# A change to a kernel

A Trainium2 kernel in raw Bass. Each change is traced through the code before it is run; then its result is given, and at the end why.

## The inputs

From the reference program:

~~~python
D_MODEL = 1024
BATCH = 1
SEQ = 256
DEPTH = 2
HEAD_DIM = 64
N_HEADS = D_MODEL // HEAD_DIM
N_HEADS_A = N_HEADS // 2
N_KV_A = N_HEADS_A // 4
N_HEADS_B = N_HEADS - N_HEADS_A
D_FF = 4 * D_MODEL
GRID_W = 64
AXIAL_THETA = 10000.0
ROPE_THETA = 500000.0
ROPE_DIM = HEAD_DIM // 4
BLOCK_Q = 128
DILATED_PATTERNS = ((128, 1), (512, 4), (2048, 16))
NORM_EPS = 1e-6
NEG_INF = -1e30
QA_W = N_HEADS_A * HEAD_DIM
KVA_W = N_KV_A * HEAD_DIM
QB_W = N_HEADS_B * HEAD_DIM
IN_W = QA_W + 2 * KVA_W + 3 * QB_W
MIX_W = QA_W + QB_W
D_MIX = D_MODEL
A_HEADS = (3 * D_MIX) // (8 * HEAD_DIM)
A_WIDTH = A_HEADS * HEAD_DIM
IDX_HEADS = 4
IDX_DIM = HEAD_DIM
DSA_TOPK_MAX = 256
B_HEADS = D_MIX // (4 * HEAD_DIM)
B_QK_DIM = HEAD_DIM // 2
B_WIDTH = B_HEADS * HEAD_DIM
SUBLN_EPS = 1e-5
C_HEADS = A_HEADS
C_WIDTH = C_HEADS * HEAD_DIM
MOBA_BLOCK = 256
MOBA_TOPK = 3
ROPE_FRACTION = 4
MAX_POS_OFFSET = 1024
Q_BLOCK = 128
MOBA_Q_BLOCK = 32
D_FF_2 = 2816
N_EXPERTS = 8
TOP_K_EXPERTS = 2
def setup_inputs(seed=0):
    out = dict(first_inputs(seed))
    for name, value in second_inputs(seed + 1).items():
        if name != "x":
            out[name + "_2"] = value
    return out
def setup_inputs(seed=0):
    import zlib
    import numpy as np
    out = dict(_drawn_inputs(seed))
    spreads = {}
    factors = {'q_norm': 4.516,
     'k_norm': 4.526,
     'out_norm_a': 2.868,
     'out_norm_b': 3.338,
     'diff_lambda_2': 8.0,
     'diff_subln_2': 8.0,
     'b_ada_2': 2.916,
     'g_attn_2': 8.0,
     'g_ffn_2': 7.713,
     'g_final_2': 5.496}
    for name, (base, spread) in spreads.items():
        noise = np.random.default_rng([zlib.crc32(name.encode()), seed]).standard_normal(out[name].shape)
        drawn = base * np.exp(spread * noise) if base else spread * noise
        out[name] = __import__('jax').numpy.asarray(drawn.astype(out[name].dtype))
    for name, factor in factors.items():
        out[name] = (out[name] * factor).astype(out[name].dtype)
    return out
~~~

## The kernel

This version passes the check below. Parts that the changes do not touch are left out, as marked.

~~~python
# ... lines 1 to 4 stand in the diff
F32 = mybir.dt.float32
F32R = mybir.dt.float32r
I32 = mybir.dt.int32
ALU = mybir.AluOpType
ACT = mybir.ActivationFunctionType
AX = mybir.AxisListType
P = 128
D = 1024
SEQ = 256
TT = SEQ // P
KC = D // P
DEPTH = 2
HD = 64
HA, KVA, HB = 8, 2, 8
QA1, KA1, VA1 = 0, HA * HD, (HA + KVA) * HD
QB1 = VA1 + KVA * HD
KB1, VB1 = QB1 + HB * HD, QB1 + 2 * HB * HD
IN1 = VB1 + HB * HD
FF1 = 4 * D
A2, I2, B2, C2 = 6, 4, 4, 6
QA2 = 0
# ... lines 26 to 32 left out
VB2 = KB2 + B2 * HD
QC2 = VB2 + B2 * HD
KC2 = QC2 + C2 * HD
VC2 = KC2 + C2 * HD
# ... lines 37 to 39 left out
TOPK = SEQ // 4
# ... lines 41 to 47 left out
FREE_RAW, FREE_SPLIT, FREE_BANKS = 6, 4, 4
# ... lines 49 to 51 left out
COL = 512
# ... lines 53 to 155 left out
def build(nc, A, out):
    ctx = ExitStack()
    with ctx:
# ... lines 159 to 186 left out
        att = sb("att", [P, 4, 20, TT])
# ... lines 188 to 195 left out
        ident, ones, before, iota = k_("ident"), k_("ones"), k_("before"), k_("iota")
# ... lines 197 to 216 left out
        bank = [ctx.enter_context(nc.psum_tensor(f"bank{i}", [P, COL], F32)) for i in range(8)]
# ... lines 218 to 220 left out
        w_used = sem("w_used")
# ... lines 222 to 230 left out
        pge_done, ksq_done = sem("pge_done"), sem("ksq_done")
        xu_done, xp_done = sem("xu_done"), sem("xp_done")
        tab_done = sem("tab_done")
        rope_b_done, rope_q_done, rope_k_done = sem("rope_b_done"), sem("rope_q_done"), sem("rope_k_done")
        rope_i_done, rope_c_done, rope_a_done = sem("rope_i_done"), sem("rope_c_done"), sem("rope_a_done")
        qt_done, qte_done = sem("qt_done"), sem("qte_done")
        sc_done, mx_done, ex_done, nrm_done = sem("sc_done"), sem("mx_done"), sem("ex_done"), sem("nrm_done")
# ... lines 238 to 242 left out
        ix_done, ixe_done = sem("ix_done"), sem("ixe_done")
# ... lines 244 to 251 left out
        ye_done, st_done, ma_done = sem("ye_done"), sem("st_done"), sem("ma_done")
        moved = sem("moved")
        acc_zero, lgt_done, lge_done = sem("acc_zero"), sem("lgt_done"), sem("lge_done")
# ... lines 255 to 264 stand in the diff
        def tiles_in(l):
            return len(in_tiles(l))
        MOE = 2 * DEPTH - 1
# ... lines 268 to 281 left out
        A1, B1 = 4, 4
        N1, N2 = 8, 10
        UNITS = {l: N1 if l < DEPTH else N2 for l in LAYERS}
        UNIT0 = {l: sum(UNITS[m] for m in LAYERS if m < l) for l in LAYERS}
        ND = B2
        PAIR0 = {l: UNIT0[l] - ND * max(0, l - DEPTH) for l in LAYERS}
        SCALE, SCALE32 = HD ** -0.5, (HD // 2) ** -0.5
        def is_diff(l, u):
            return l >= DEPTH and u < ND
# ... lines 291 to 312 left out
        def y_chunk(l, u):
            if l < DEPTH:
                return 4 + u if u < B1 else u - B1
            return 5 + u - ND if u < ND + C2 // 2 else u - ND - C2 // 2
        TURNS1, TURNS2 = 7, 9
        TURN0 = {l: sum(TURNS1 if m < DEPTH else TURNS2 for m in LAYERS if m < l) for l in LAYERS}
        def turn_of(l, b):
            dup = IN2 - IN1
            if l < DEPTH:
                col = [QB1, QB1 + P, KB1, KB1 + P, QB1 + 2 * P, QB1 + 3 * P, KB1 + 2 * P, KB1 + 3 * P,
                       QA1, QA1 + P, QA1 + 2 * P, QA1 + 3 * P]
# ... lines 324 to 327 left out
            got += [[("prj", QC2 + P * i), ("prj", KC2 + P * i)] for i in range(3)]
            got += [[("prj", QA2), ("prj", QA2 + P)], [("prj", QA2 + 2 * P), ("dup", 0)]]
            return got[b]
        TURN_CHUNK2 = (0, 2, 3, 5, 7, 9, 11, 13, 15)
        def turn_chunk(l, b):
            return 2 * b if l < DEPTH else TURN_CHUNK2[b]
# ... lines 334 to 340 stand in the diff
        PGE0 = {l: FREE_BANKS + TT * sum(GROUPS1 if m < DEPTH else GROUPS2 for m in LAYERS if m < l) for l in LAYERS}
        ROOTS1, ROOTS2 = 2 * TT + 4, 2 * TT + 1
        ROOT0 = {l: sum(ROOTS1 if m < DEPTH else ROOTS2 for m in LAYERS if m < l) + (TT if l >= DEPTH else 0) for l in LAYERS}
# ... lines 344 to 349 left out
        def sp_set(s, u):
            return scr(X_SP + ((2 * u + s) % 4) * COL, COL, TT, SEQ)
        def pt_set(s):
            return scr(X_PT + s * COL, COL)
# ... lines 354 to 361 left out
        k_rows = h[:, :, 2 * P + HA * HD:2 * P + (HA + KVA) * HD]
# ... lines 363 to 396 left out
        def _(sp):
# ... lines 398 to 445 left out
            def ada_piece(l, k, n):
# ... lines 447 to 452 left out
                else:
                    src = A["w_ada_2"][l].rearrange("(k p) n -> p k n", p=P)
                    sp.dma_start(to.unsqueeze(1), src[:, bass.ds(k, 1), n * PIECE:(n + 1) * PIECE]).then_inc(ada_in[n], 16)
# ... lines 456 to 565 left out
        def _(pool):
            roots = [0]
            def root(o, n):
                roots[0] += 1
                pool.wait_ge(ms_done, roots[0])
                pool.tensor_tensor(stat[:, 2, o:o + n], stat[:, 1, o:o + n], half[:, 0:1].broadcast_to([P, n]), ALU.pow).then_inc(rstd_done, 1)
# ... lines 572 to 576 left out
            for l in range(DEPTH):
                pool.dma_start(qkg[:, l, 0, :], A["q_norm"][l:l + 1, :].broadcast_to([P, HD])).then_inc(v_in, 16)
                pool.dma_start(qkg[:, l, 1, :], A["k_norm"][l:l + 1, :].broadcast_to([P, HD])).then_inc(v_in, 16)
                pool.dma_start(subg[:, l, :], A["diff_subln_2"][l:l + 1, :].broadcast_to([P, HD])).then_inc(v_in, 16)
                pool.dma_start(lam[:, l, :], A["diff_lambda_2"][l:l + 1].rearrange("a b c -> a (b c)").broadcast_to([P, 4 * 32])
                             ).then_inc(v_in, 16)
            with nc.allow_non_contiguous_dma(reason="256 positions"):
                pool.dma_start(posi[:, :].unsqueeze(2), A["positions_2"].rearrange("a (t p) -> p t a", p=P)).then_inc(v_in, 16)
# ... lines 585 to 588 left out
            def lo_of(l, *ks):
                for k in ks:
                    lo(TILE0[l] + k, (SLOT0[l] + k) % RAW, width_of(l, k))
# ... lines 592 to 595 left out
            def gain_tables(l):
# ... lines 597 to 601 left out
                for i in range(2):
                    g = qkg[:, l, i, :]
                    pool.tensor_tensor(g_tables[:, 2 * i], cos, g.unsqueeze(1).broadcast_to([P, TT, HD]), ALU.mult)
# ... lines 605 to 612 left out
            for l in LAYERS:
                if l == 0:
                    norm_roots()
                if l != DEPTH:
                    lo_of(l, 0, 1)
                if l:
# ... lines 619 to 637 stand in the diff
                    ff_lo(l)
                norm_roots()
# ... lines 640 to 648 left out
                if l == DEPTH - 1:
                    lo_of(l + 1, 0, 1)
# ... lines 651 to 653 left out
        def _(dve):
# ... lines 655 to 689 left out
            def turn(gain, shift):
                m = turned[0]
                turned[0] += 1
                for k in range(KC):
# ... lines 694 to 697 left out
                    else:
                        dve.tensor_scalar(htf[:, k, :], src, gain(k), shift(k), ALU.mult, ALU.add).then_inc(tpe_done, 1)
# ... lines 700 to 732 left out
            dve.nop().then_inc(pge_done, FREE_BANKS)
# ... lines 734 to 802 left out
            for l in LAYERS:
                m = l % DEPTH
                U0, NU, T0 = UNIT0[l], UNITS[l], TILE0[l]
# ... lines 806 to 823 left out
                def masked_max(u):
                    for s in range(2):
                        j = 2 * u + s
                        dve.wait_ge(sc_done, 2 * (U0 + u) + s + 1)
                        if s == 0 and u >= 2:
                            dve.wait_ge(pta_t, U0 + u - 1)
                        if s == 1 and pairs_before(l, u - 1) > PAIR0[l]:
                            dve.wait_ge(ptb_t, pairs_before(l, u - 1))
                        for t in range(TT):
# ... lines 833 to 835 left out
                            if l < DEPTH and u >= B1:
                                a = 2 * (u - B1) + s
                                dve.tensor_scalar(to, src, nrq[:, a, t:t + 1], -TAKEN, ALU.mult, ALU.min, accum_out=least
                                                  ).then_inc(mx_done, 1)
                            else:
                                if l < DEPTH:
                                    mask = k_("dilated", TT, SEQ)
                                elif u < ND + C2 // 2:
# ... lines 844 to 846 left out
                                dve.tensor_tensor_reduce(to, src, mask[:, t], -SCALE32 if is_diff(l, u) else -SCALE, -TAKEN,
                                                         ALU.add, ALU.min, least).then_inc(mx_done, 1)
                def normalise(u):
                    r = att[:, 3, 2 * u:2 * u + 2, :]
                    dve.wait_ge(ex_done, 4 * (U0 + u + 1))
                    link(dve.reciprocal(r, att[:, 2, 2 * u:2 * u + 2, :]))
                    p0, p1 = sp_set(0, u), sp_set(1, u)
                    if is_diff(l, u):
                        link(dve.scalar_tensor_tensor(r[:, 1, :], r[:, 1, :], nlam[:, m:m + 1], att[:, 2, 2 * u, :],
                                                      ALU.mult, ALU.mult))
                        for t in range(TT):
                            dve.scalar_tensor_tensor(p0[:, t], p1[:, t], r[:, 1, t:t + 1], p0[:, t], ALU.mult, ALU.add
                                                     ).then_inc(nrm_done, 2)
                    else:
                        for s, p in enumerate((p0, p1)):
                            dve.tensor_tensor(p, p, r[:, s, :].unsqueeze(2).broadcast_to([P, TT, SEQ]), ALU.mult).then_inc(nrm_done, 2)
                def second_out(u):
                    k = pairs_before(l, u)
                    dve.wait_ge(ptb_t, k + 1)
                    dve.wait_ge(av_done, U0 + u)
                    dve.tensor_copy(pt_set(1), bank[PT[1]][:, :]).then_inc(ptb_done, 1)
                def y_low(u):
                    k, half_ = y_chunk(l, u), bank[OB][:, (u % 2) * SEQ:(u % 2 + 1) * SEQ]
                    dve.wait_ge(yh_done, pairs_before(l, u) + 1)
                    if l < DEPTH:
                        hi_, lo_ = (hid_hi, hid_lo) if u < B1 else (hT_hi, hT_lo)
                        dve.scalar_tensor_tensor(lo_[:, k % 4, :], half_, gcol[:, G_OUT + KC * m + k:G_OUT + KC * m + k + 1],
                                                 hi_[:, k % 4, :].bitcast(F32), ALU.mult, ALU.subtract).then_inc(yl_done, 1)
                    else:
                        dve.tensor_tensor(hT_lo[:, k, :], half_, hT_hi[:, k, :].bitcast(F32), ALU.subtract).then_inc(yl_done, 1)
                if l < DEPTH:
# ... lines 878 to 880 left out
                    dve.wait_ge(pge_done, PGE0[l] + 2 * TT)
                    pr = [k_("pr_cos", TT, 16), k_("pr_sin", TT, 16)]
                    rope_of(heads_of(QB1, 2 * HB, HD), 2 * HB, 8, *pr, *early(2 * HB * 16), rope_b_done)
                    def squares_of(rows, heads, o, eps_in, scale):
                        link(dve.tensor_reduce(stat[:, 0, o:o + TT * heads].rearrange("p (t h) -> p t h", t=TT),
                                               rows.rearrange("p t (h d) -> p t h d", h=heads), AX.X, ALU.add))
                        dve.tensor_scalar(stat[:, 1, o:o + TT * heads], stat[:, 0, o:o + TT * heads], scale, eps_in,
                                          ALU.mult, ALU.add).then_inc(ms_done, 1)
                        roots[0] += 1
                    def axial_parts(src, heads, i, tmp):
                        v, w = heads_of(src, heads, HD), tmp.rearrange("p t (h d) -> p t h d", h=heads)
                        for t in range(TT):
# ... lines 893 to 895 left out
                            for o, k in ((0, 16), (16, 0)):
                                s = s4[:, :, o:o + 16].unsqueeze(1).broadcast_to([P, heads, 2, 16])
                                mark(dve.tensor_tensor(w4[:, :, :, o:o + 16], v4[:, :, :, k:k + 16], s, ALU.mult))
                        settle()
                        link(dve.tensor_tensor(v, v, g_tables[:, 2 * i].unsqueeze(2).broadcast_to([P, TT, heads, HD]), ALU.mult))
                    def query_rows():
                        dve.wait_ge(pge_done, PGE0[l] + 3 * TT)
                        dve.wait_ge(ksq_done, 2 * TT * m + TT)
                        squares_of(q_rows, HA, 8, HD * EPS, 1.0)
                        dve.wait_ge(tab_done, m + 1)
                        axial_parts(QA1, HA, 0, q_rows)
                    def query_sum():
                        v, w = heads_of(QA1, HA, HD), q_rows.rearrange("p t (h d) -> p t h d", h=HA)
                        dve.tensor_tensor(v, v, w, ALU.add).then_inc(rope_q_done, 1)
                        dve.wait_ge(rstd_done, roots[0])
# ... lines 911 to 917 stand in the diff
                        v, w = heads_of(KA1, KVA, HD), k_rows.rearrange("p t (h d) -> p t h d", h=KVA)
                        link(dve.tensor_tensor(v, v, w, ALU.add))
                        dve.wait_ge(rstd_done, roots[0])
                        r = stat[:, 2, 24:24 + KVA * TT].rearrange("p (t i) -> p t i", t=TT).unsqueeze(3)
                        to = h[:, :, 0:2 * P].rearrange("p t (i d n) -> p t i d n", i=KVA, d=2)
                        for d in range(2):
                            ins = dve.tensor_tensor(to[:, :, :, d, :], v, r.broadcast_to([P, TT, KVA, HD]), ALU.mult)
# ... lines 925 to 928 left out
                    def part_mean(o):
                        dve.wait_ge(ys_done, parted[0] + 1)
                        parted[0] += 1
                        dve.tensor_scalar(stat[:, 1, o:o + TT], bank[5 if o == 2 else 2][:, 0:TT], 1.0 / (HA * HD), EPS, ALU.mult, ALU.add
                                          ).then_inc(ms_done, 1)
                        roots[0] += 1
                    def add_part(c, banks, o, used, last):
                        dve.wait_ge(w_used, FREE_SPLIT + T0 + tiles_in(l) + used + 1)
                        for t in range(TT):
                            at = x[:, t, c * COL:(c + 1) * COL]
                            ins = dve.scalar_tensor_tensor(at, bank[banks[t]][:, :], stat[:, 2, o + t:o + t + 1], at, ALU.mult, ALU.add)
                            if last:
# ... lines 941 to 968 stand in the diff
                    add_part(1, SC[0:2], 4, 3, True)
                else:
# ... lines 971 to 974 left out
                    dve.wait_ge(pge_done, PGE0[l] + TT)
                    rope_of(heads_of(QI2, I2 + 1, HD), I2 + 1, 8, *r64, *early((I2 + 1) * 16), None)
# ... lines 977 to 979 left out
                    dve.wait_ge(pge_done, PGE0[l] + 2 * TT)
                    rope_of(heads_of(QB2, 4 * B2, 32), 4 * B2, 4, *r32, *early(4 * B2 * 8), rope_b_done)
                    selw = scr(X_SELW, TT * SEQ, TT, SEQ)
                    dve.wait_ge(rope_b_done, l + 1)
                    for i in range(I2):
# ... lines 985 to 987 left out
                        dve.tensor_scalar(r, bank[IX_BANKS[i]][:, :].rearrange("p (t n) -> p t n", t=TT),
                                          HD ** -0.5 * I2 ** -0.5, 0.0, ALU.mult, ALU.max).then_inc(ixe_done, 1)
                        dve.wait_ge(ixe_done, n)
# ... lines 991 to 999 left out
                    def pick(k):
                        t, phase = k % 2, k // 2 % 2
                        m8 = rt[:, 12 + t, :, :].rearrange("p a b -> p (a b)")[:, 0:8]
                        if picked[t]:
                            dve.wait_ge(dve_chain, picked[t])
                        if phase == 0:
                            picked[t] = mark(dve.max(m8, selw[:, t]))
                        else:
                            picked[t] = mark(dve.match_replace(selw[:, t], m8, selw[:, t], TAKEN))
                    def finish_picks():
                        settle()
                        link(dve.tensor_scalar(selw, selw, TAKEN / 2, MASKED, ALU.is_gt, ALU.mult))
                        link(dve.tensor_tensor(selw, selw, k_("causal", TT, SEQ), ALU.add))
                    yh4 = yd.rearrange("p t (h d) -> p t h d", h=B2)
                    squared = scr(0, TT * B2 * HD)
                    def diff_squares():
                        dve.wait_ge(av_done, U0 + ND)
                        first = att[:, 3, 0:2 * ND, :].rearrange("p (u s) t -> p s t u", s=2)[:, 0].unsqueeze(3).broadcast_to([P, TT, B2, HD])
                        dve.tensor_tensor(yh4, bank[OB][:, :].rearrange("p (t u n) -> p t u n", t=TT, u=B2), first, ALU.mult
                                          ).then_inc(yd_copied, 1)
                        dve.wait_ge(yd_copied, m + 1)
                        link(dve.tensor_tensor(squared.rearrange("p (t n) -> p t n", t=TT), yd, yd, ALU.mult))
                        o = slice(8, 8 + TT * B2)
                        link(dve.tensor_reduce(stat[:, 0, o], squared.rearrange("p (a n) -> p a n", n=HD), AX.X, ALU.add))
                        dve.tensor_scalar(stat[:, 1, o], stat[:, 0, o], 1.0 / HD, SUB_EPS, ALU.mult, ALU.add).then_inc(ms_done, 1)
                        roots[0] += 1
                    def diff_scale():
                        dve.wait_ge(rstd_done, roots[0])
                        r = stat[:, 2, 8:8 + TT * B2].rearrange("p (t h) -> p t h", t=TT).unsqueeze(3).broadcast_to([P, TT, B2, HD])
                        link(dve.tensor_tensor(yh4, yh4, r, ALU.mult))
                        for t in range(TT):
                            g = subg[:, m, :].unsqueeze(1).broadcast_to([P, B2, HD])
                            dve.tensor_tensor(yh4[:, t], yh4[:, t], g, ALU.mult).then_inc(yd_normed, 1)
                    def diff_low():
                        dve.wait_ge(ydh_done, m + 1)
                        src = bank[4][:, :].rearrange("p (k n) -> p k n", k=2)
                        dve.tensor_tensor(hT_lo[:, 3:5, :], src, hT_hi[:, 3:5, :].bitcast(F32), ALU.subtract).then_inc(ydl_done, 1)
# ... lines 1037 to 1066 stand in the diff
                    for c in range(D // COL):
                        x_update(c, True, lambda t: bank[(FA, SC)[c][t]][:, :],
                                 lambda: dve.wait_ge(w_used, FREE_SPLIT + T0 + tiles_in(l) + 3 + c))
# ... lines 1070 to 1178 left out
                    link(dve.tensor_tensor(cmp[:, 1], cmp[:, 1], k_("earlier", NE, NE), ALU.mult))
# ... lines 1180 to 1221 left out
                def add_output(n):
                    dve.wait_ge(st_done, n + 1)
                    for t in range(TT):
                        for c in range(2):
                            at = acc[:, t, c * COL:(c + 1) * COL]
                            dve.wait_ge(ma_done, 4 * n + 1)
                            dve.tensor_tensor(at, bank[4 + 2 * t + c][:, :], at, ALU.add).then_inc(ma_done, 1)
# ... lines 1229 to 1256 left out
                with dve.If(full > P):
                    dve.tensor_scalar(pos, pos, -float(P), None, ALU.add).then_inc(moved, 1)
# ... lines 1259 to 1276 left out
        def _(act):
# ... lines 1278 to 1285 left out
            def hi_of(l, *ks):
                for k in ks:
                    hi(width_of(l, k))
            updates = [0]
            def squares():
# ... lines 1291 to 1293 left out
                for t in range(TT):
                    if updates[0]:
                        act.wait_ge(xu_done, TT * (updates[0] - 1) + t + 1)
                    act.activation(h[:, t, :], x[:, t, :], ACT.Square, accum_out=stat[:, 0, t:t + 1]).then_inc(ss_done, 1)
# ... lines 1298 to 1309 left out
            def ada_gates(l):
                for i, b in enumerate(GATE_BANKS[l]):
                    act.wait_ge(ada_t, 5 * l + 2 + i)
                    act.activation(scr(X_ADA + i * COL, COL), bank[b][:, :], ACT.Copy).then_inc(ada_e, 1)
# ... lines 1314 to 1324 left out
            for l in LAYERS:
                m = l % DEPTH
                U0, NU, T0, Q0 = UNIT0[l], UNITS[l], TILE0[l], TURN0[l]
# ... lines 1328 to 1341 left out
                def empty(c, n, banks, used):
                    act.wait_ge(w_used, FREE_SPLIT + T0 + used)
                    for t in range(TT):
                        act.activation(prj[:, t, c:c + n], bank[banks[t]][:, 0:n], ACT.Copy).then_inc(pge_done, 1)
                def square_rows(rows, n, banks):
                    for t in range(TT):
                        act.activation(rows[:, t], bank[banks[t]][:, 0:n], ACT.Square).then_inc(ksq_done, 1)
                def turned_out(*bs):
                    for b in bs:
                        w, k = len(turn_of(l, b)), turn_chunk(l, b)
                        act.wait_ge(qt_done, Q0 + b + 1)
                        src = bank[(TURN_BANK1 if l < DEPTH else TURN_BANK2)[b]][:, 0:w * SEQ].rearrange("p (a n) -> p a n", a=w)
                        act.activation(qkT[:, k:k + w, :], src, ACT.Copy).then_inc(qte_done, 1)
                def soft_exp(u):
                    for s in range(2):
                        j = 2 * u + s
                        for t in range(TT):
                            act.wait_ge(mx_done, 4 * (U0 + u) + 2 * s + t + 1)
                            p = sp_set(s, u)[:, t]
                            act.activation(p, p, ACT.Exp, bias=att[:, 1, j, t:t + 1], scale=-1.0, accum_out=att[:, 2, j, t:t + 1]
                                           ).then_inc(ex_done, 1)
                def first_out(u):
                    act.wait_ge(pta_t, U0 + u + 1)
                    act.wait_ge(av_done, U0 + u)
                    act.activation(pt_set(0), bank[PT[0]][:, :], ACT.Copy).then_inc(pta_done, 1)
                def y_high(u):
                    k, half_ = y_chunk(l, u), bank[OB][:, (u % 2) * SEQ:(u % 2 + 1) * SEQ]
                    act.wait_ge(av_done, U0 + u + 1)
                    if l < DEPTH:
                        act.activation(y_square(u), half_, ACT.Square).then_inc(ysq_done, 1)
                        to = hid_hi if u < B1 else hT_hi
                        act.activation(to[:, k % 4, :], half_, ACT.Copy, scale=gcol[:, G_OUT + KC * m + k:G_OUT + KC * m + k + 1]
                                       ).then_inc(yh_done, 1)
                    else:
# ... lines 1376 to 1409 stand in the diff
                else:
                    empty(QI2, QB2 - QI2, FA, 2)
                    hi_of(l, 4, 5)
                    empty(QB2, COL, FB, 4)
                    if l == DEPTH:
                        act.wait_ge(gate_out, 16 * l)
                    turned_out(0, 1)
# ... lines 1417 to 1453 stand in the diff
                    hi()
                J = steps(l)
                t0 = ring.start = FF0[l]
                squares()
                turn()
                def first_tiles():
                    if l == DEPTH:
                        ring.stage()
                    hi_of(l + 1, 0, 1)
# ... lines 1463 to 1509 left out
                else:
# ... lines 1511 to 1520 left out
                    def output(n, used):
# ... lines 1522 to 1524 left out
                        for c in range(2):
                            act.activation(scr(X_YE + c * COL, COL), bank[2 + c][:, :], ACT.Copy).then_inc(ye_done, 1)
# ... lines 1527 to 1562 left out
        def _(pe):
# ... lines 1564 to 1627 left out
            def gate_rows(l, banks):
                for i, b in enumerate(banks):
# ... lines 1630 to 1632 left out
                    pe.matmul(bank[b][:, :], ones, big[:, o:o + COL], start=True, stop=True).then_inc(ada_t, 1)
            ub = 0
            for l in LAYERS:
                m = l % DEPTH
                U0, NU, T0, Q0 = UNIT0[l], UNITS[l], TILE0[l], TURN0[l]
                evacuated = PGE0[l]
# ... lines 1639 to 1646 left out
                def in_tile(i, to, waits_rows=False):
                    c, n, k0, nk = in_tiles(l)[i]
                    if waits_rows:
                        pe.wait_ge(hl_done, 2 * (turned[0] - 1) + 1 + k0 // 4)
                    rows_of(banks_of(to), lhs, n, k0, nk, k0 == 0, k0 + nk == KC)
                def turn_heads(b):
                    to = (TURN_BANK1 if l < DEPTH else TURN_BANK2)[b]
                    for i, (where, c) in enumerate(turn_of(l, b)):
                        for t in range(TT):
                            src = prj[:, t, c:c + P] if where == "prj" else h[:, t, c:c + P]
                            o = i * SEQ + t * P
                            ins = pe.transpose(bank[to][:, o:o + P], src, ident)
                    ins.then_inc(qt_done, 1)
                def chunks_in(n):
                    pe.wait_ge(qte_done, Q0 + n)
                def scores(u):
                    if u:
                        pe.wait_ge(mx_done, 4 * (U0 + u - 1) + 2)
# ... lines 1665 to 1672 left out
                def turn_scores(u):
                    n0 = 4 * (U0 + u)
                    for s in range(1 if is_diff(l, u) else 2):
                        if s == 0:
                            pe.wait_ge(nrm_done, n0 + (4 if is_diff(l, u) else 2))
                            pe.wait_ge(pta_done, U0 + u)
                        else:
                            pe.wait_ge(nrm_done, n0 + 4)
# ... lines 1681 to 1686 left out
                def values(u):
                    pe.wait_ge(pta_done, U0 + u + 1)
# ... lines 1689 to 1708 left out
                def squares_sum(u0, to):
                    pe.wait_ge(ysq_done, PAIR0[l] + u0 + 4)
                    for t in range(TT):
                        for i in range(4):
                            ins = pe.matmul(bank[to][:, t:t + 1], y_square(u0 + i)[:, t * P:(t + 1) * P], ones[:, 0:1],
                                            start=i == 0, stop=i == 3)
                    ins.then_inc(ys_done, 1)
                def out_tile(i, to, first, last):
                    a = OUT_TILES[i][1]
                    def left(k, t):
                        if l < DEPTH and a:
                            s = slice(t * P, (t + 1) * P)
                            return hid_hi[:, k - 4, s], hid_lo[:, k - 4, s]
                        return lhs(k, t)
                    rows_of(banks_of(to), left, COL, 4 * a, 4, first, last)
                in_tile(0, FA, True)
                in_tile(1, FA, True)
                in_tile(2, FB)
                in_tile(3, FB)
# ... lines 1728 to 1774 stand in the diff
                    pe.wait_ge(xp_done, 3 * TT * l + 2 * TT)
                    out_tile(2, FA, True, True)
                    out_tile(3, SC[0:2], True, True)
                else:
# ... lines 1779 to 1851 stand in the diff
                turn_rows()
                if l >= DEPTH:
# ... lines 1854 to 1856 left out
                if l < MOE:
# ... lines 1858 to 1860 left out
                    def step(j, first=False):
                        up([bank[0], bank[1]], lhs, TT, COL, waits_rows=isinstance(j, int) and j == 0)
# ... lines 1863 to 1983 left out
~~~

## The check

Each version is built for the chip and then run in the instruction-level simulator with its race detector on. The run must end, and the outputs must be finite and agree with the reference within bounds. A version can fail by a data race, a semaphore race, a deadlock, NaN or inf, wrong values, a read of memory that it has not written, or a refusal by the build. The simulator fills memory that was never written with NaN and refuses most reads of bytes that still belong to an earlier tile. The race detector takes semaphore waits and drains, with what follows from them, as order. Queue order serves between TensorE's matmuls and transposes, except in the row-tile case below; on another engine it does not order a compute instruction's write after an earlier compute instruction's read, whatever the distance. It also counts as data races, when nothing orders them, two engines on one PSUM bank and 32-partition quadrant, reads included; two matmuls from different row tiles of one tiling mode into one bank and quadrant; and two Pool instructions in which different Q7 cores both read or both write the same 16 partitions, the cores being counted from each operand's start partition. A wait on an engine's compute instruction covers its earlier compute instructions. Most reads of SBUF or PSUM bytes last written under another tensor's name are refused, padding included.

## Change 1, to the kernel above

~~~diff
--- before.py
+++ after.py
@@ -1,4 +1,5 @@
 from contextlib import ExitStack
+import itertools
 import numpy as np
 import concourse.bass as bass
 from concourse import mybir
@@ -255,10 +256,11 @@
         flag_done, out_done = sem("flag_done"), sem("out_done")
         LAYERS = range(2 * DEPTH)
         BLOCK1, BLOCK2 = range(DEPTH), range(DEPTH, 2 * DEPTH)
-        IN_TILES1 = [(c, COL, 4 * a, 4) for c in (QB1, KB1, QA1, VB1) for a in range(2)] + [(KA1, 2 * P, 0, KC)]
+        IN_TILES1 = ([(c, COL, 4 * a, 4) for c in (QB1, KB1, QA1) for a in range(2)] + [(KA1, 2 * P, 0, KC)]
+                     + [(VB1, COL, 4 * a, 4) for a in range(2)])
         IN_TILES2 = ([(QI2, QB2 - QI2, 4 * a, 4) for a in range(2)] + [(QB2, COL, 4 * a, 4) for a in range(2)]
-                     + [(VB2, B2 * HD, 0, KC)] + [(c, C2 * HD, 4 * a, 4) for c in (QC2, KC2, VC2) for a in range(2)]
-                     + [(QA2, COL, 4 * a, 4) for a in range(2)])
+                     + [(VB2, B2 * HD, 0, KC)] + [(c, C2 * HD, 4 * a, 4) for c in (QC2, KC2) for a in range(2)]
+                     + [(QA2, COL, 4 * a, 4) for a in range(2)] + [(VC2, C2 * HD, 4 * a, 4) for a in range(2)])
         OUT_TILES = [(0, 1), (1, 1), (0, 0), (1, 0)]
         def in_tiles(l):
             return IN_TILES1 if l < DEPTH else IN_TILES2
@@ -334,7 +336,7 @@
         FA, FB, SC, OB = (4, 5), (6, 7), (0, 1, 2), 3
         PT = FB
         TURN_BANK1 = (0, 1, 2, 3, 4, 5, 4)
-        TURN_BANK2 = (4, 5, 6, 7, 4, 5, 4, 5, 4)
+        TURN_BANK2 = (2, 3, 6, 7, 4, 5, 4, 5, 4)
         IX_BANKS = (0, 1, 2, 3)
         GATE_BANKS = [(4, 5, 6, 7)] * (DEPTH - 1) + [(1, 2, 3, 1)]
         GROUPS1, GROUPS2 = 5, 7
@@ -619,19 +621,17 @@
                     norm_roots()
                 if l < DEPTH:
                     gain_tables(l)
-                    lo_of(l, 6, 7)
+                    lo_of(l, 6, 7, 8)
                     root(8, HA * TT)
-                    lo_of(l, 8, 9)
                     root(24, KVA * TT)
-                    lo_of(l, 10, 11)
+                    lo_of(l, 9, 10, 11, 12)
                     root(2, TT)
-                    lo_of(l, 12)
                     ff_lo(l)
                     root(4, TT)
                 else:
-                    lo_of(l, 5, 6, 7, 8, 9, 10, 11, 12)
+                    lo_of(l, 5, 6, 7, 8, 9, 10, 11, 12, 13, 14)
                     root(8, TT * B2)
-                    lo_of(l, 13, 14, 15, 16)
+                    lo_of(l, 15, 16)
                     if l == MOE:
                         pool.wait_ge(av_done, UNIT0[l] + UNITS[l])
                         pool.memset(big[:, 0:TT * D], 0.0).then_inc(acc_zero, 1)
@@ -911,7 +911,7 @@
                         link(dve.tensor_scalar(nrq, stat[:, 2, 8:8 + TT * HA].rearrange("p (t h) -> p h t", t=TT), -1.0, None,
                                                ALU.mult))
                     def key_rows():
-                        dve.wait_ge(pge_done, PGE0[l] + 5 * TT)
+                        dve.wait_ge(pge_done, PGE0[l] + 4 * TT)
                         dve.wait_ge(ksq_done, 2 * TT * m + 2 * TT)
                         squares_of(k_rows, KVA, 24, EPS, 1.0 / HD)
                         axial_parts(KA1, KVA, 1, k_rows)
@@ -941,28 +941,26 @@
                                 updated(ins)
                             else:
                                 ins.then_inc(xp_done, 1)
-                    for n in range(NU + 3):
-                        if 0 <= n - 2 < NU:
-                            second_out(n - 2)
+                    for n in range(NU + 2):
                         if n < NU:
                             masked_max(n)
                         if n == 6:
                             part_mean(2)
-                        if 0 <= n - 3 < NU:
-                            y_low(n - 3)
-                        if n == 7:
+                        if 0 <= n - 1 < NU:
+                            second_out(n - 1)
+                        if n == 8:
                             dve.wait_ge(rstd_done, roots[0])
                             add_part(0, FA, 2, 0, False)
-                        if n == 9:
-                            add_part(1, FA, 2, 1, False)
-                        if n == 1:
-                            query_rows()
                         if n < NU:
                             normalise(n)
-                        if n == 2:
+                        if 0 <= n - 2 < NU:
+                            y_low(n - 2)
+                        if n == 0:
+                            query_rows()
+                        if n == 1:
                             query_sum()
-                        if n == 3:
                             key_rows()
+                    add_part(1, FA, 2, 1, False)
                     part_mean(4)
                     dve.wait_ge(rstd_done, roots[0])
                     add_part(0, FA, 4, 2, False)
@@ -1037,30 +1035,33 @@
                     def late(heads):
                         a = rope_rows
                         return [a[:, :, i * 192:i * 192 + heads * 16] for i in range(2)]
-                    for n in range(NU + 3):
-                        if n == 6:
-                            diff_squares()
-                        if 0 <= n - 2 < NU and not is_diff(l, n - 2):
-                            second_out(n - 2)
-                        if n == ND + C2 // 2:
-                            finish_picks()
-                            diff_scale()
+                    picks = iter(range(4 * (TOPK // 8)))
+                    for n in range(NU + 2):
                         if n < NU:
                             masked_max(n)
-                        if ND <= n - 3 < NU:
-                            y_low(n - 3)
-                        for k in range(5 * n, min(5 * n + 5, 4 * (TOPK // 8))):
-                            pick(k)
+                        if 0 <= n - 1 < NU and not is_diff(l, n - 1):
+                            second_out(n - 1)
                         if n < NU:
                             normalise(n)
+                        if ND <= n - 2 < NU:
+                            y_low(n - 2)
                         if n == 2:
                             dve.wait_ge(pge_done, PGE0[l] + 5 * TT)
                             rope_of(heads_of(QC2, 2 * C2, HD), 2 * C2, 8, *r64, *late(2 * C2), rope_c_done)
-                        if n == 5:
-                            dve.wait_ge(pge_done, PGE0[l] + 7 * TT)
+                        if n == 3:
+                            dve.wait_ge(pge_done, PGE0[l] + 6 * TT)
+                            dve.wait_ge(rope_c_done, m + 1)
                             rope_of(heads_of(QA2, A2 + 1, HD), A2 + 1, 8, *r64, *late(A2 + 1), None)
                             doubled(KA2, 0, rope_a_done)
-                        if n == 8:
+                        if n == 5:
+                            diff_squares()
+                        if n < 6:
+                            for k in itertools.islice(picks, (10, 10, 4, 0, 4, 4)[n]):
+                                pick(k)
+                        if n == 6:
+                            diff_scale()
+                            finish_picks()
+                        if n == 7:
                             diff_low()
                     rows_used[0] += 1
                     dve.wait_ge(row_in, 16 * rows_used[0])
@@ -1376,34 +1377,33 @@
                         act.activation(hT_hi[:, k, :], half_, ACT.Copy).then_inc(yh_done, 1)
                 if l < DEPTH:
                     empty(QB1, COL, FA, 2)
-                    hi_of(l, 4)
-                    hi_of(l, 5)
+                    hi_of(l, 4, 5)
                     empty(KB1, COL, FB, 4)
-                    hi_of(l, 6)
+                    hi_of(l, 6, 7)
                     if l:
                         act.wait_ge(gate_out, 16 * l)
-                    turned_out(0, 1)
-                    hi_of(l, 7)
-                    turned_out(2, 3)
+                    turned_out(0, 1, 2, 3)
                     empty(QA1, COL, FA, 6)
                     square_rows(q_rows, COL, FA)
-                    for n in range(NU + 3):
-                        if 0 <= n - 2 < NU:
-                            first_out(n - 2)
-                        if 0 <= n - 3 < NU:
-                            y_high(n - 3)
+                    for n in range(NU + 2):
                         if n < NU:
                             soft_exp(n)
+                        if 0 <= n - 1 < NU:
+                            first_out(n - 1)
+                        if 0 <= n - 2 < NU:
+                            y_high(n - 2)
+                        if n == 0:
+                            empty(KA1, 2 * P, FB, 7)
+                            square_rows(k_rows, KVA * HD, FB)
+                            hi_of(l, 8, 9)
                         if n == 1:
-                            empty(VB1, COL, FA, 8)
+                            hi_of(l, 10)
+                            empty(VB1, COL, FA, 9)
                         if n == 2:
-                            empty(KA1, 2 * P, FA, 9)
-                            square_rows(k_rows, KVA * HD, FA)
-                        if n == 3:
+                            hi_of(l, 11)
                             turned_out(4, 5, 6)
-                        if n < 5:
-                            hi_of(l, 8 + n)
-                        if n == 7:
+                            hi_of(l, 12)
+                        if n == 8:
                             hi()
                         if n == 9:
                             hi()
@@ -1417,37 +1417,37 @@
                     hi_of(l, 6, 7)
                     empty(VB2, B2 * HD, FA, 5)
                     turned_out(2, 3)
-                    for n in range(NU + 3):
-                        if 0 <= n - 2 < NU:
-                            first_out(n - 2)
-                        if n == 8:
+                    for n in range(NU + 2):
+                        if n < NU:
+                            soft_exp(n)
+                        if 0 <= n - 1 < NU:
+                            first_out(n - 1)
+                        if ND <= n - 2 < NU:
+                            y_high(n - 2)
+                        if n == 0:
+                            hi_of(l, 8)
+                            empty(QC2, C2 * HD, FA, 7)
+                        if n == 1:
+                            hi_of(l, 9)
+                            empty(KC2, C2 * HD, FA, 9)
+                            hi_of(l, 10)
+                        if n == 2:
+                            hi_of(l, 11)
+                            empty(QA2, COL, FA, 11)
+                            hi_of(l, 12)
+                        if n == 3:
+                            turned_out(4, 5, 6)
+                            hi_of(l, 13, 14)
+                        if n == 5:
+                            hi_of(l, 15)
+                            empty(VC2, C2 * HD, FA, 13)
+                            hi_of(l, 16)
+                        if n == 6:
+                            turned_out(7, 8)
+                        if n == 7:
                             act.wait_ge(yd_t, m + 1)
                             act.activation(hT_hi[:, 3:5, :], bank[4][:, :].rearrange("p (k n) -> p k n", k=2), ACT.Copy
                                            ).then_inc(ydh_done, 1)
-                        if ND <= n - 3 < NU:
-                            y_high(n - 3)
-                        if n < NU:
-                            soft_exp(n)
-                        if n == 0:
-                            empty(QC2, C2 * HD, FA, 7)
-                            hi_of(l, 8)
-                        if n == 1:
-                            empty(KC2, C2 * HD, FA, 9)
-                            hi_of(l, 9, 10)
-                        if n == 2:
-                            empty(VC2, C2 * HD, FA, 11)
-                            hi_of(l, 11, 12)
-                        if n == 3:
-                            turned_out(4, 5)
-                            hi_of(l, 13, 14)
-                        if n == 4:
-                            empty(QA2, COL, FA, 13)
-                            hi_of(l, 15)
-                        if n == 5:
-                            turned_out(6)
-                            hi_of(l, 16)
-                        if n == 6:
-                            turned_out(7, 8)
                     ring.stage(3 if l < MOE else MORE_RAW, 3)
                     loads0 = list(ring.loads)
                     hi()
@@ -1728,47 +1728,47 @@
                 if l < DEPTH:
                     pe.wait_ge(pge_done, evacuated + TT)
                     in_tile(4, FA)
-                    in_tile(5, FA)
                     pe.wait_ge(rope_b_done, l + 1)
                     for b in range(4):
                         turn_heads(b)
+                    in_tile(5, FA)
                     for n in range(NU + 2):
+                        if n < B1:
+                            chunks_in((2, 3, 4, 4)[n])
+                        if n == B1:
+                            chunks_in(TURNS1)
                         if n < NU:
-                            if n < B1:
-                                chunks_in((2, 3, 4, 4)[n])
-                            elif n == B1:
-                                chunks_in(TURNS1)
                             scores(n)
-                        if 0 <= n - 1 < NU:
-                            turn_scores(n - 1)
                         if n == 0:
+                            in_tile(6, FB)
                             pe.wait_ge(ksq_done, 2 * TT * l + TT)
-                            in_tile(6, FA)
+                            in_tile(7, FA)
                         if n == 1:
-                            in_tile(7, FA)
+                            in_tile(8, FA)
                         if n == 2:
-                            pe.wait_ge(pge_done, evacuated + 4 * TT)
-                            in_tile(8, FA)
-                        if n == 6:
-                            squares_sum(0, FA[1])
-                        if n == 3:
                             pe.wait_ge(rope_q_done, l + 1)
-                            pe.wait_ge(ksq_done, 2 * TT * (l + 1))
                             turn_heads(4)
                             turn_heads(5)
                             pe.wait_ge(rope_k_done, l + 1)
                             chunks_in(5)
                             turn_heads(6)
-                        if n == 6:
+                        if n == 5:
+                            squares_sum(0, FA[1])
+                        if n == 7:
                             pe.wait_ge(yl_done, PAIR0[l] + B1)
                             pe.wait_ge(ms_done, ROOT0[l] + TT + 3)
                             out_tile(0, FA, True, True)
-                        if n >= 2:
-                            pe.wait_ge(pge_done, evacuated + (4 if n - 2 < B1 else 5) * TT)
-                            values(n - 2)
-                        if n == 8:
+                        if n == 9:
                             pe.wait_ge(xp_done, 3 * TT * l + TT)
                             out_tile(1, FA, True, True)
+                        if 0 <= n - 1 < NU:
+                            if n == 1:
+                                pe.wait_ge(ksq_done, 2 * TT * (l + 1))
+                            turn_scores(n - 1)
+                        if n >= 2:
+                            if n == 2:
+                                pe.wait_ge(pge_done, evacuated + 5 * TT)
+                            values(n - 2)
                     pe.wait_ge(mx_done, 4 * (U0 + NU))
                     squares_sum(B1, SC[2])
                     pe.wait_ge(yl_done, PAIR0[l] + NU)
@@ -1779,73 +1779,74 @@
                     pe.wait_ge(rope_i_done, m + 1)
                     turn_heads(0)
                     turn_heads(1)
-                    chunks_in(2)
+                    in_tile(4, FA)
                     for i in range(I2):
+                        chunks_in(2)
                         s = slice(HD * (i % 2), HD * (i % 2) + HD)
                         for t in range(TT):
                             ins = pe.matmul(bank[IX_BANKS[i]][:, t * SEQ:(t + 1) * SEQ], qkT[s, i // 2, t * P:(t + 1) * P],
                                             qkT[s, 2, :], start=True, stop=True)
                         ins.then_inc(ix_done, 1)
-                    in_tile(4, FA)
                     pe.wait_ge(rope_b_done, l + 1)
                     turn_heads(2)
                     turn_heads(3)
+                    pe.wait_ge(pge_done, evacuated + 3 * TT)
+                    in_tile(5, FA)
                     chunks_in(4)
                     for n in range(NU + 2):
                         if n < 3:
                             pe.wait_ge(ixe_done, I2 * m + min(n + 2, I2))
                         if n == ND:
-                            chunks_in(5)
-                        if n == ND + 1:
-                            chunks_in(6)
-                        if n == ND + 2:
                             chunks_in(7)
                         if n == ND + 3:
                             chunks_in(TURNS2)
                         if n < NU:
                             scores(n)
-                        if 0 <= n - 1 < NU:
-                            turn_scores(n - 1)
-                        if n < 3:
-                            pe.wait_ge(pge_done, evacuated + (3 + n) * TT)
-                            in_tile(5 + 2 * n, FA)
-                            in_tile(6 + 2 * n, FA)
+                        if n == 0:
+                            in_tile(6, FA)
+                        if n == 1:
+                            pe.wait_ge(pge_done, evacuated + 4 * TT)
+                            in_tile(7, FA)
+                            in_tile(8, FA)
+                        if n == 2:
+                            pe.wait_ge(pge_done, evacuated + 5 * TT)
+                            in_tile(9, FA)
+                            in_tile(10, FA)
                         if n == 3:
                             pe.wait_ge(rope_c_done, m + 1)
                             pe.wait_ge(pge_done, evacuated + 6 * TT)
                             turn_heads(4)
                             turn_heads(5)
-                            chunks_in(6)
+                            chunks_in(5)
+                            turn_heads(6)
+                        if n == 4:
+                            chunks_in(7)
                             in_tile(11, FA)
-                        if n == 4:
+                        if n == 5:
                             in_tile(12, FA)
-                        if n == 5:
-                            pe.wait_ge(pge_done, evacuated + 7 * TT)
-                            turn_heads(6)
                         if n == 6:
                             pe.wait_ge(rope_a_done, m + 1)
                             turn_heads(7)
-                            chunks_in(7)
                             turn_heads(8)
-                        if n == 8:
+                        if n == 7:
                             pe.wait_ge(yd_normed, TT * (m + 1))
                             for c in range(2):
                                 for t in range(TT):
                                     o = c * SEQ + t * P
                                     ins = pe.transpose(bank[FA[0]][:, o:o + P], yd[:, t, c * P:(c + 1) * P], ident)
                             ins.then_inc(yd_t, 1)
-                        if n >= 2:
-                            if n == 2:
-                                pe.wait_ge(ixe_done, I2 * (m + 1))
-                            pe.wait_ge(pge_done, evacuated + (3 if n - 2 < ND else 6 if n - 2 < ND + C2 // 2 else 7) * TT)
-                            values(n - 2)
                         if n == 9:
                             pe.wait_ge(ydl_done, m + 1)
                             pe.wait_ge(yl_done, PAIR0[l] + C2 // 2)
                             out_tile(0, FA, True, False)
-                        if n == 10:
-                            pe.wait_ge(mx_done, 4 * (U0 + NU))
-                            out_tile(1, SC[0:2], True, False)
+                        if 0 <= n - 1 < NU:
+                            turn_scores(n - 1)
+                        if n >= 2:
+                            if n == ND + 2:
+                                pe.wait_ge(pge_done, evacuated + 7 * TT)
+                            values(n - 2)
+                    pe.wait_ge(mx_done, 4 * (U0 + NU))
+                    out_tile(1, SC[0:2], True, False)
                     pe.wait_ge(yl_done, PAIR0[l] + NU - ND)
                     out_tile(2, FA, False, True)
                     out_tile(3, SC[0:2], False, True)
~~~

### Trace

1. The hunks, in order.
 - Import of `itertools`.
 - `IN_TILES1`: KA1 becomes tile 6, VB1 becomes tiles 7 and 8. `IN_TILES2`: QA2 becomes 9 and 10, VC2 becomes 11 and 12.
 - `TURN_BANK2`: turns 0 and 1 move from banks 4, 5 to banks 2, 3.
 - Pool: `lo_of` calls regrouped around the `root` calls.
 - DVE `key_rows`: `pge_done` threshold goes from 5*TT to 4*TT.
 - - DVE block 1 loop: NU+2 trips, `second_out(n-1)`, `y_low(n-2)`, row work earlier.
 - DVE block 2 loop: same shift, picks drawn from an iterator, `diff_squares` at 5, `diff_scale` at 6, `diff_low` at 7.
 - ACT block 1 and block 2 loops: `first_out(n-1)`, `y_high(n-2)`, `empty` calls reordered (KA1 through FB).
 - PE block 1: tile 6 into FB, `squares_sum(0, FA[1])` from n == 6 to n == 5, out tiles at 7 and 9, `turn_scores` and `values` at the end of the trip.
 - PE block 2: tile 4 before the index matmuls, tiles, turns and transposes moved.

2. Tile counts. `IN_TILES1` has 6+1+2 = 9 entries, so out tiles remain 9..12. `IN_TILES2` has 2+2+1+4+2+2 = 13, so out tiles remain 13..16. ACT `empty(KA1, 2 * P, FB, 7)` waits for tiles 0..6 and `empty(VB1, COL, FA, 9)` for tiles 0..8. Block 2 `empty(QA2, COL, FA, 11)` and `empty(VC2, C2 * HD, FA, 13)` agree too. `pge_done` order in block 1 is QB1, KB1, QA1, KA1, VB1, so 4*TT is right for `key_rows` and 5*TT for the values. Closed.

3. Does tile 6 in FB overwrite KB1 before it is emptied? PE passes `pe.wait_ge(rope_b_done, l + 1)` first, and the DVE rope behind it waits `PGE0[l] + 2 * TT`. FB is therefore empty. The first `turn_scores(0)` into `PT = FB` sits behind `pe.wait_ge(ksq_done, 2 * TT * (l + 1))`, and the ACT squares of k_rows follow the KA1 copies. Closed by that wait.

4. Do turns 0 and 1 in banks 2 and 3 collide with the index matmuls? `chunks_in(2)` stands before the first matmul of the `IX_BANKS` loop, so both evacuations have ended. Tile 4 now goes to FA before it. `rope_i_done` follows DVE's `pge_done` wait for QI2, so FA is empty. What last used banks 2 and 3 before the layer is in left-out lines. No fault is shown.

5. Pool, block 1: `lo_of(l, 6, 7, 8)` precedes `root(8)`. Four split slots make tile 8 wait for tile 4, which PE issues before any score. Then 9..12 follow `root(24)`; tile 12 waits for tile 8, issued by PE at n = 1. Block 2 runs to 14 before `root(8)`; tile 14 needs tile 10, issued at n = 2. Neither needs a root that is still blocked. Closed.

6. First trips of block 1, layer 0 (U0 = 0, PAIR0 = 0, NU = 8).
 - n = 0: PE `scores(0)`, tiles 6 and 7. DVE `masked_max(0)`, `normalise(0)`, `query_rows()`. ACT `soft_exp(0)`, the KA1 copy and its squares. Tile 7 waits for the q_rows squares, which ACT does before its loop.
 - n = 1: PE `scores(1)`, tile 8, `turn_scores(0)`. ACT `soft_exp(1)`, then `first_out(0)`, which waits `pta_t` 1.
 - n = 2: PE `scores(2)`, the q and k turns, `turn_scores(1)`, `values(0)`. DVE does `query_sum()` and `key_rows()` in its trip 1; these need roots 8 and 24, which Pool supplies. PE's `chunks_in(5)` needs ACT's trip-2 `turned_out(4, ...)`. That comes after ACT's `soft_exp(2)`, `first_out(1)` and `y_high(0)`.

7. Does that last chain close? ACT trip 2 calls `first_out(1)`, which waits `pta_t, U0 + 2`, before `turned_out(4, 5, 6)`. `pta_t` 2 would come from PE's `turn_scores(1)`. PE issues that at the end of n = 2, after `chunks_in(5)`, i.e. `qte_done >= Q0 + 5`. `qte_done` is raised only by `turned_out`. Before the loop ACT performs turns 0..3, so the value is Q0+4. The fifth needs `turned_out(4, ...)`, which stands behind `first_out(1)` in ACT program order. PE therefore waits for ACT and ACT waits for PE.

8. Could `pta_t` reach 2 earlier? `first_out` counts one turn per unit: `act.wait_ge(pta_t, U0 + u + 1)`. DVE's `masked_max` uses `pta_t, U0 + u - 1` for u >= 2, the same unit count. PE's `turn_scores(0)` at n = 1 gives 1, and only `turn_scores(1)` gives 2. The increment itself is in left-out lines, but both readers fix its rate. In the earlier form, ACT's trip 3 called `first_out(1)` and PE had already issued `turn_scores(1)` at its n = 2, ahead of the n == 3 turns. There the chain was open; here it is a cycle.

9. A second place of the same kind is `squares_sum(0, FA[1])` at n == 5. It begins with `pe.wait_ge(ysq_done, PAIR0[l] + u0 + 4)`, i.e. 4. The increments come from `y_high(u)`, one per unit, as `squares_sum(B1, ...)` needing PAIR0+8 confirms for eight units. `y_high(3)` first does `act.wait_ge(av_done, U0 + u + 1)`, i.e. 4. `values(n - 2)` for unit 3 is issued by PE at n = 5, but at the end of the trip, behind `squares_sum`. When PE stands at the wait, units 0, 1 and 2 are issued, so `av_done` can be at most 3 and `ysq_done` at most 3.

10. Is `av_done` really one per unit? `first_out(u)` waits `U0 + u`, and `diff_squares` waits `U0 + ND` for four units, so it is. Previously `squares_sum(0)` ran at n == 6, after `values(3)` of n = 5. The new position makes PE wait on work that it has yet to issue. This cycle depends on no timing either.

11. Block 2 for comparison. At n = 3 PE issues turns 4 and 5, then `chunks_in(5)`, while ACT's trip 3 calls `first_out(2)` before `turned_out(4, 5, 6)`. `first_out(2)` needs `pta_t` U0+3, from `turn_scores(2)` at the end of PE's n = 3. This is the same cycle again. `diff_squares` at DVE trip 5 waits for `values(3)`, which has no such partner.

12. Weighing. Layer 0 runs first. The PE and ACT queues meet the cycle at trip 2: `chunks_in(5)` against `first_out(1)`. Should that one be resolved by unseen lines, trip 5 holds `squares_sum(0)` ahead of `values(3)`. Both are fixed by program order on every schedule, and no race or bad value needs to occur earlier. The forecast is a deadlock in layer 0.

Verdict before the run: it deadlocks (chance of passing: 3 in 100).

### Result

The version failed with a data race.

~~~text
PsumBankConflict: PSUM bank conflict (core 0): PE WRITE(bank4) and the earlier Activation READ(bank4) both use PSUM bank 4, partitions 0-31, and nothing orders them: the earlier instruction is Activation instruction #45 and engine PE is only synchronized with Activation instructions through #42.
Prior Instruction I-5139 : ACT Activation wait:S[w_used]>=13 out=[dt.float32@big_set+1792:[[6144, 128], [1, 512]]] in=[dt.float32@bank4_set:[[512, 128], [1, 512]], 0, 1, 0] func=ActivationFunctionType.Copy  update:S[pge_done]++1
Current Instruction I-8002 :  PE Matmult wait:S[rope_q_done]>=1 out=[dt.float32@bank4_set:[[512, 128], [1, 128]]] in=[dt.float32@const_set:[[1932, 128], [1, 128]], dt.float32@big_set:[[6144, 128], [1, 128]]] start_tensor_calc=True stop_tensor_calc=True is_transpose=True tile_size=(128, 128) tile_position=(0, 0) 
~~~

## Trying a fix

PE's transpose I-8002 waits `rope_q_done` and writes bank 4 (`TURN_BANK1[4]`). The ACT reader, #45, waits `w_used>=13`, FREE_SPLIT 4 plus 9: `empty(VB1, COL, FA, 9)`. PE knows ACT only through #42. The change put turn 4 ahead of the `evacuated + 5 * TT` wait; its former `ksq_done` wait followed both FA copies. Block 2 repeats this: turns 7 and 8 precede the `7 * TT` wait for VC2. A repair needs those waits first. Moving the block 1 turns behind `values(0)` supplies one and also opens the cycle of steps 6 to 8, where ACT's `first_out(1)` needs `turn_scores(1)`. A wait alone would leave that. Block 2's n == 3 turns move likewise (step 11), and `squares_sum(0, FA[1])` must follow `values(3)` (steps 9 and 10).

~~~diff
--- before.py
+++ after.py
@@ -1746,12 +1746,5 @@
                         if n == 1:
                             in_tile(8, FA)
-                        if n == 2:
-                            pe.wait_ge(rope_q_done, l + 1)
-                            turn_heads(4)
-                            turn_heads(5)
-                            pe.wait_ge(rope_k_done, l + 1)
-                            chunks_in(5)
-                            turn_heads(6)
-                        if n == 5:
+                        if n == 6:
                             squares_sum(0, FA[1])
                         if n == 7:
@@ -1770,4 +1763,11 @@
                                 pe.wait_ge(pge_done, evacuated + 5 * TT)
                             values(n - 2)
+                        if n == 2:
+                            pe.wait_ge(rope_q_done, l + 1)
+                            turn_heads(4)
+                            turn_heads(5)
+                            pe.wait_ge(rope_k_done, l + 1)
+                            chunks_in(5)
+                            turn_heads(6)
                     pe.wait_ge(mx_done, 4 * (U0 + NU))
                     squares_sum(B1, SC[2])
@@ -1813,11 +1813,4 @@
                             in_tile(9, FA)
                             in_tile(10, FA)
-                        if n == 3:
-                            pe.wait_ge(rope_c_done, m + 1)
-                            pe.wait_ge(pge_done, evacuated + 6 * TT)
-                            turn_heads(4)
-                            turn_heads(5)
-                            chunks_in(5)
-                            turn_heads(6)
                         if n == 4:
                             chunks_in(7)
@@ -1827,4 +1820,5 @@
                         if n == 6:
                             pe.wait_ge(rope_a_done, m + 1)
+                            pe.wait_ge(pge_done, evacuated + 7 * TT)
                             turn_heads(7)
                             turn_heads(8)
@@ -1843,7 +1837,12 @@
                             turn_scores(n - 1)
                         if n >= 2:
-                            if n == ND + 2:
-                                pe.wait_ge(pge_done, evacuated + 7 * TT)
                             values(n - 2)
+                        if n == 3:
+                            pe.wait_ge(rope_c_done, m + 1)
+                            pe.wait_ge(pge_done, evacuated + 6 * TT)
+                            turn_heads(4)
+                            turn_heads(5)
+                            chunks_in(5)
+                            turn_heads(6)
                     pe.wait_ge(mx_done, 4 * (U0 + NU))
                     out_tile(1, SC[0:2], True, False)
~~~

Both FA copies now precede the turns that reuse banks 4 and 5. ACT can finish `first_out(1)` and `y_high(0)` before turn 4, and `y_high(3)` before PE waits at n == 6. Turn and unit counts are unchanged; `chunks_in(TURNS1)` and `chunks_in(7)` still follow. The main risk is in left-out lines: banks 2 and 3 at the start of block 2, scratch overlaps, and the waits inside `values` and `turn_scores`. Visible orders close, so passing is somewhat likely. Chance of passing: 66 in 100.

The patched version passed the check.

The pass confirms that the patched order satisfies the check; it was not run on a chip. It cures the race by ordering ACT's VB1 copies before the turns. The cycles and the block 2 mends were not run alone. `squares_sum(0, FA[1])` returns to n == 6, and the turns of block 1's n == 2 and block 2's n == 3 no longer stand ahead of `turn_scores` and `values`. At n == 3 in block 2 both `turn_scores(2)` and `values(1)` must come before `chunks_in(5)`, since ACT's `first_out(2)` waits `pta_t` for U0 + 3 and `av_done` for U0 + 2.

## Why change 1 failed

The rule is the check's: two engines may not touch one PSUM bank and quadrant unordered. Before the change KA1 was emptied after VB1, so `ksq_done` at `2 * TT * (l + 1)` covered both. The Trainium skill's PSUM page names TensorE writing while ScalarE reads as `PSUM_COLLISION`. If the accesses overlap on a chip, that error can be raised, and V projections not yet copied can be overwritten.

The trace in hindsight. Step 6 listed "the q and k turns" at n = 2 without asking who last read their banks. Step 2 checked that 5*TT was right "for the values", and never asked what PE writes into FA before reaching that wait. Setting `TURN_BANK1[4]` beside the VB1 copy, and the new order of copies beside the `ksq_done` wait, would have shown the gap.

Step 12's "no race or bad value needs to occur earlier" is false: `turn_heads(4)` precedes `chunks_in(5)` in PE order, so the race is met first.

The cycles of steps 7, 9 and 11 follow from the printed order, given one increment per unit of `pta_t`, `av_done` and `ysq_done`. The failing run stopped before it could show them. The patched version has none of them: `turn_scores(1)` and `values(0)` precede the block 1 turns, `values(3)` precedes `squares_sum(0, FA[1])`, and `turn_scores(2)` and `values(1)` precede block 2's `chunks_in(5)`.

To carry over. When a change reorders evacuations on one engine, recheck each wait that covered several of them through the last one, and find for every later TensorE write to those PSUM banks a wait that stands before it. When a deadlock is found, also check the writes that the queue issues just ahead of the blocked wait.
